# A change to a kernel

A Trainium2 kernel in Tile. Each change is traced through the code before it is run; then its result is given, and at the end why.

## The inputs

From the reference program:

~~~python
D_MODEL = 1024
BATCH = 1
SEQ = 512
DEPTH = 2
HEAD_DIM = 64
A_HEADS = 8
A_KV_HEADS = 2
B_GROUPS = ((128, 1), (512, 4), (2048, 16))
B_HEADS_PER_GROUP = 4
B_HEADS = len(B_GROUPS) * B_HEADS_PER_GROUP
GRID_W = 64
ROPE_THETA = 10000.0
Q_BLOCK = 128
N_EXPERTS = 16
N_GROUPS = 4
EXPERTS_PER_GROUP = N_EXPERTS // N_GROUPS
TOP_K = 2
D_EXPERT = 256
LN_EPS = 1e-5
RMS_EPS = 1e-6
DN_ALPHA = (2.0 * DEPTH) ** 0.25
DN_BETA = (8.0 * DEPTH) ** -0.25
A_Q = A_HEADS * HEAD_DIM
A_KV = A_KV_HEADS * HEAD_DIM
B_W = B_HEADS * HEAD_DIM
B_OUT = B_HEADS_PER_GROUP * HEAD_DIM
N_IN = A_Q + 2 * A_KV + 3 * B_W + 2 * D_MODEL
IN_SPLITS = (A_Q, A_Q + A_KV, A_Q + 2 * A_KV, A_Q + 2 * A_KV + B_W,
             A_Q + 2 * A_KV + 2 * B_W, A_Q + 2 * A_KV + 3 * B_W)
kernel_name = "hybrid_gqa_dilated_moe_encoder"
_drawn_inputs = setup_inputs
def setup_inputs(seed: int = 0) -> dict:
    key = jax.random.key(seed)
    ks = jax.random.split(key, 24)
    f32 = jnp.float32
    n = lambda k, shape, sc: jax.random.normal(k, shape, f32) * sc
    d = D_MODEL
    return {
        "x": n(ks[0], (BATCH, SEQ, d), 1.0),
        "c": n(ks[1], (BATCH, d), 1.0),
        "w_ada": n(ks[2], (DEPTH, d, 6 * d), 0.5 * d ** -0.5),
        "b_ada": n(ks[3], (DEPTH, 6 * d), 0.02),
        "w_in": n(ks[4], (DEPTH, d, N_IN), d ** -0.5),
        "q_norm_g": 1.0 + n(ks[5], (DEPTH, HEAD_DIM), 0.02),
        "k_norm_g": 1.0 + n(ks[6], (DEPTH, HEAD_DIM), 0.02),
        "w_branch_a": n(ks[7], (DEPTH, A_Q, d), A_Q ** -0.5),
        "w_branch_b": n(ks[8], (DEPTH, B_OUT, d), B_OUT ** -0.5),
        "w_out": n(ks[9], (DEPTH, d, d), DN_BETA * d ** -0.5),
        "ln1_g": 1.0 + n(ks[10], (DEPTH, d), 0.02),
        "ln1_b": n(ks[11], (DEPTH, d), 0.02),
        "w_router": n(ks[12], (d, N_EXPERTS), d ** -0.5),
        "router_bias": n(ks[13], (N_EXPERTS,), 0.01),
        "w_exp_gate": n(ks[14], (DEPTH, N_EXPERTS, d, D_EXPERT), d ** -0.5),
        "w_exp_up": n(ks[15], (DEPTH, N_EXPERTS, d, D_EXPERT), d ** -0.5),
        "w_exp_down": n(ks[16], (DEPTH, N_EXPERTS, D_EXPERT, d), DN_BETA * D_EXPERT ** -0.5),
        "ln2_g": 1.0 + n(ks[17], (DEPTH, d), 0.02),
        "ln2_b": n(ks[18], (DEPTH, d), 0.02),
    }
def setup_inputs(seed=0):
    import zlib
    import numpy as np
    out = dict(_drawn_inputs(seed))
    spreads = {}
    factors = {'b_ada': 4.042, 'q_norm_g': 25.739, 'k_norm_g': 25.245, 'router_bias': 3.338}
    for name, (base, spread) in spreads.items():
        noise = np.random.default_rng([zlib.crc32(name.encode()), seed]).standard_normal(out[name].shape)
        drawn = base * np.exp(spread * noise) if base else spread * noise
        out[name] = __import__('jax').numpy.asarray(drawn.astype(out[name].dtype))
    for name, factor in factors.items():
        out[name] = (out[name] * factor).astype(out[name].dtype)
    return out
~~~

## The kernel

This version passes the check below. Parts that the changes do not touch are left out, as marked.

~~~python
from contextlib import ExitStack
import numpy as np
import concourse.bass as bass
import concourse.tile as tile
from concourse import mybir
F32 = mybir.dt.float32
F32R = mybir.dt.float32r
BF16 = mybir.dt.bfloat16
I32 = mybir.dt.int32
AF = mybir.ActivationFunctionType
OP = mybir.AluOpType
X = mybir.AxisListType.X
PSUM = bass.MemoryType.PSUM
DRAM = bass.MemoryType.DRAM
P = 128
S = 512
D = 1024
NT = S // P
DEPTH = 2
HD = 64
NE = 16
NG = 4
CAP = 128
LIM = CAP
ALPHA = float((2.0 * DEPTH) ** 0.25)
LN_EPS = 1e-5
RMS_EPS = 1e-6
FAR = 1.0e6
NEG = -1.0e30
_COLS = {}
def constants():
    parts = []
    off = [0]
    def add(name, a):
        a = np.asarray(a, np.float32).reshape(P, -1)
        _COLS[name] = (off[0], a.shape[1])
        off[0] += a.shape[1]
        parts.append(a)
# ... lines 39 to 42 left out
    row = np.repeat(np.arange(S // 64), 64).astype(np.float32)
    col = np.tile(np.arange(64), S // 64).astype(np.float32)
    inv = (10000.0 ** (-np.arange(0, 32, 2, dtype=np.float64) / 32)).astype(np.float32)
    ang = np.concatenate([row[:, None] * inv, col[:, None] * inv], -1).astype(np.float64)
    cos = np.repeat(np.cos(ang), 2, axis=-1)
    sin = np.repeat(np.sin(ang), 2, axis=-1)
# ... lines 49 to 51 left out
    slope = np.exp2(-8.0 * np.arange(1, 13) / 12).astype(np.float32)
    def bias(g, dist, valid):
        b = -slope[4 * g:4 * g + 4, None, None] * dist[None].astype(np.float32)
        b = np.where(valid[None], b, np.float32(NEG))
        return b[[0, 2, 1, 3]].transpose(1, 0, 2)
    d0 = np.abs(np.arange(256)[None, :] - 64 - p[:, None])
    add("bias0", bias(0, d0, d0 <= 64))
    d1 = np.abs(p[None, :] - p[:, None])
    add("bias1", bias(1, 4 * d1, d1 <= 64))
    add("bias2", bias(2, 4 * d1, d1 % 4 == 0))
    add("slot0", np.tile(np.arange(NE) * CAP, (P, 1)))
    add("enc4", np.tile(4 - np.arange(16) % 4, (P, 1)))
    sel = np.zeros((P, 2, P))
    for i in range(4):
        sel[i, i % 2, (i // 2) * 64:(i // 2) * 64 + 64] = 1.0
# ... lines 67 to 69 left out
def build(tc, A, out, dbg=None):
    nc = tc.nc
    dbg = dbg or {}
    with ExitStack() as es:
        pool = lambda **k: es.enter_context(tc.tile_pool(**k))
        cst = pool(name="cst", bufs=1)
        wp = pool(name="wp", bufs=2)
        fp = pool(name="fp", bufs=NF4)
        rp = pool(name="rp", bufs=NROW)
        sp = pool(name="sp", bufs=6)
        sm = pool(name="sm", bufs=4)
        ps = pool(name="ps", bufs=1, space=PSUM)
        dr = pool(name="dr", bufs=1, space=DRAM)
        V, ACT, PE, PO, SY = nc.vector, nc.scalar, nc.tensor, nc.gpsimd, nc.sync
        def f4(name, shape, dt=F32):
            return fp.tile([P] + list(shape), dt, tag="f4", name=name)
        def sc(name, shape, dt=F32, p=P):
            return sp.tile([p] + list(shape), dt, tag="sc", name=name)
        def small(name, shape, dt=F32, bufs=4, p=P):
            return sm.tile([p] + list(shape), dt, tag=name, name=name, bufs=bufs)
        def pmm(shape, name="mm"):
            return ps.tile(shape, F32, tag="mm", name=name, bufs=3)
        def ptp(shape, name="tp", dt=F32):
            return ps.tile(shape, dt, tag="tp", name=name, bufs=2)
        def pat(shape, name="at"):
            return ps.tile(shape, F32, tag="at", name=name, bufs=3)
        def dump(name, ap, view):
            if name in dbg:
                SY.dma_start(view(dbg[name]), ap)
        csrc = A["consts"]
        ct = {}
        for n in ("ident", "ones", "tri", "cos", "sin", "bias0", "bias1", "bias2", "slot0", "enc4", "sel", "mhalf"):
            o, w = _COLS[n]
            t = cst.tile([P, w], F32, name="c_" + n)
            ACT.dma_start(t, csrc[:, o:o + w])
            ct[n] = t
        ident, ones = ct["ident"], ct["ones"]
        trib = cst.tile([P, P], BF16, name="trib")
        V.tensor_copy(trib, ct["tri"])
        oneb = cst.tile([P, P], BF16, name="oneb")
# ... lines 110 to 112 left out
        enc4 = ct["enc4"]
        selv = ct["sel"].rearrange("p (a b) -> p a b", a=2)
        mhalf = ct["mhalf"]
        cond = cst.tile([P, 8], F32, name="cond")
        craw = cst.tile([P, 8], F32, name="craw")
        ACT.dma_start(craw, A["c"].rearrange("o (k p) -> p (o k)", p=P))
        ACT.activation(cond, craw, AF.Sigmoid)
        V.tensor_mul(cond, cond, craw)
        wrt = cst.tile([P, 8, NE], F32, name="wrt")
        ACT.dma_start(wrt, A["w_router"].rearrange("(k p) e -> p k e", p=P))
        rbias = cst.tile([P, NE], F32, name="rbias")
        ACT.dma_start(rbias, A["router_bias"][None, :].to_broadcast([P, NE]))
        xbuf = dr.tile([NE * CAP, D], F32, name="xbuf")
        moddr = {(l, k): dr.tile([1, D], F32, name=f"mod{l}_{k}") for l in range(DEPTH) for k in range(6)}
        xdr = dr.tile([S, D], F32, name="xdr")
        def wraw(src, shape, name="raw"):
            raw = wp.tile([P] + shape, F32, tag="raw", name=name, bufs=NRAW)
            SY.dma_start(raw, src)
            return raw
        def wsplit(src, shape):
            raw = wraw(src, shape)
            H = wp.tile([P] + shape, F32R, tag="wH", name="wH")
            L = wp.tile([P] + shape, F32R, tag="wL", name="wL")
            a = shape[0]
            n = 2
            for i in range(n):
                s = slice(i * a // n, (i + 1) * a // n)
                ACT.copy(H[:, s], raw[:, s])
                V.tensor_sub(L[:, s], raw[:, s], H[:, s].bitcast(F32))
            return H, L
        def gemm3(o, ks, lf, rf):
            n = len(ks)
            for i, k in enumerate(ks):
                lH, lL = lf(k)
                rH, rL = rf(k)
                PE.matmul(o, lhsT=lH, rhs=rH, start=(i == 0), stop=False)
                PE.matmul(o, lhsT=lH, rhs=rL, start=False, stop=False)
                PE.matmul(o, lhsT=lL, rhs=rH, start=False, stop=(i == n - 1))
        def row_load(src):
            r = rp.tile([P, D], F32, tag="row", name="row")
            ACT.dma_start(r, src.to_broadcast([P, D]))
            return r
        def ada_acc(l, c):
            acc = sc("acc", [512])
            PO.memset(acc, 0.0)
            PO.dma_start(acc[0:1, :], A["b_ada"][l:l + 1, c * 512:(c + 1) * 512])
            for h in range(2):
                raw = wraw(A["w_ada"][l, h * 512:(h + 1) * 512, c * 512:(c + 1) * 512]
                           .rearrange("(k p) n -> p k n", p=P), [4, 512], name="araw")
                for k in range(4):
                    V.scalar_tensor_tensor(acc, raw[:, k, :], cond[:, 4 * h + k:4 * h + k + 1], acc,
                                           op0=OP.mult, op1=OP.add)
            return acc
        def ada_now(l, kind):
            r = rp.tile([P, D], F32, tag="row", name="row")
            for i in range(2):
                acc = ada_acc(l, 2 * kind + i)
                p = pmm([P, 512], "adap")
                PE.matmul(p, lhsT=ones, rhs=acc, start=True, stop=True)
                if kind in (1, 4):
                    V.tensor_scalar(r[:, i * 512:(i + 1) * 512], p, 1.0, None, op0=OP.add)
                else:
                    V.tensor_copy(r[:, i * 512:(i + 1) * 512], p)
            return r
        def ada_later(l, kind, i):
            acc = ada_acc(l, 2 * kind + i)
            p = pmm([P, 512], "adap")
            PE.matmul(p[0:1, :], lhsT=ones[:, 0:1], rhs=acc, start=True, stop=True)
            r = sc("adar", [512])
            if kind in (1, 4):
                V.tensor_scalar(r[0:1, :], p[0:1, :], 1.0, None, op0=OP.add)
            else:
                V.tensor_copy(r[0:1, :], p[0:1, :])
            PO.dma_start(moddr[l, kind][:, i * 512:(i + 1) * 512], r[0:1, :])
        def pool_rsqrt(name, src, eps, mult, n):
            r = small(name, [n])
            PO.tensor_scalar(r, src, mult, eps, op0=OP.mult, op1=OP.add)
            PO.tensor_tensor(r, r, mhalf[:, :n], op=OP.pow)
            return r
        def norm(src, name, g, b):
            st = small("st", [2, 6])
            for i in range(2):
                V.bn_stats(st[:, i, :], src[:, i * 512:(i + 1) * 512])
            mv = small("mv", [2])
            V.bn_aggr(mv, st.rearrange("p a b -> p (a b)"))
            r = pool_rsqrt("rstd", mv[:, 1:2], LN_EPS, 1.0, 1)
            n = f4(name, [D])
            V.scalar_tensor_tensor(n, src, mv[:, 0:1], g, op0=OP.subtract, op1=OP.mult)
            V.scalar_tensor_tensor(n, n, r, b, op0=OP.mult, op1=OP.add)
            return n
        def transposes(src, dst, n, w=P):
            for i in range(n):
                PE.transpose(dst[:, i, :], src(i), ident)
        def split_ps(p, H, L):
            ACT.copy(H, p)
            V.tensor_sub(L, p, H.bitcast(F32))
        def tcols(t):
            return slice(t * P, (t + 1) * P)
        def layer(l, xt):
# ... lines 212 to 220 left out
            for t in range(NT):
                n = norm(xt[t], "hn", r_sc, r_sh)
                dump(f"h{l}", n, lambda a: a[tcols(t)])
                for q in range(2):
                    p = ptp([P, 4, P])
                    transposes(lambda i: n[:, (4 * q + i) * P:(4 * q + i + 1) * P], p, 4)
                    for j in range(2):
                        split_ps(p[:, 2 * j:2 * j + 2, :], hH[2 * q + j][:, :, tcols(t)], hL[2 * q + j][:, :, tcols(t)])
            def hcol(k, s):
                return hH[k // 2][:, k % 2, s], hL[k // 2][:, k % 2, s]
            def wblk(c):
                return wsplit(w_in[:, c:c + 256].rearrange("(k p) n -> p k n", p=P), [8, 256])
            gq = small("gqk", [2, HD], bufs=2)
            ACT.dma_start(gq[:, 0, :], A["q_norm_g"][l:l + 1, :].to_broadcast([P, HD]))
            ACT.dma_start(gq[:, 1, :], A["k_norm_g"][l:l + 1, :].to_broadcast([P, HD]))
            t1 = small("t1", [2, NT, HD], bufs=1)
            t2 = small("t2", [2, NT, HD], bufs=1)
            for j in range(2):
                g = gq[:, j, :]
                V.tensor_mul(t1[:, j], cosv, g[:, None, :].to_broadcast([P, NT, HD]))
                gp = g.rearrange("p (d two) -> p d two", two=2)
                for e in range(2):
                    V.tensor_mul(t2[:, j].rearrange("p t (d two) -> p t d two", two=2)[:, :, :, e],
                                 sinv.rearrange("p t (d two) -> p t d two", two=2)[:, :, :, e],
                                 gp[:, None, :, 1 - e].to_broadcast([P, NT, 32]))
            qk = [f4(f"qk{t}", [640]) for t in range(NT)]
            vA = small("vA", [NT, P], bufs=1)
            for b in range(3):
                H, L = wblk(256 * b)
                for t in range(NT):
                    p = pmm([P, 256])
                    gemm3(p, range(8), lambda k: hcol(k, tcols(t)), lambda k: (H[:, k, :], L[:, k, :]))
                    if b < 2:
                        ACT.copy(qk[t][:, 256 * b:256 * b + 256], p)
                    else:
                        ACT.copy(qk[t][:, 512:640], p[:, 0:128])
# ... lines 257 to 291 left out
            if l == 0:
                zero = f4("zero", [D])
                PO.memset(zero, 0.0)
                for e in range(NE):
                    PO.dma_start(xbuf[e * CAP:(e + 1) * CAP, :], zero)
            aT = [f4(f"aT{i}", [2, S]) for i in range(2)]
            for pr in range(4):
                av = pat([P, S], "av")
                for e in range(2):
# ... lines 301 to 303 left out
                    pT = [rp.tile([P, 2, S], F32, tag="row", name=f"pT{i}") for i in range(2)]
# ... lines 305 to 326 left out
            if l + 1 < DEPTH:
                todo += [(l + 1, k, i) for k in (1, 0) for i in range(2)]
            def ada_step():
                if todo:
                    ada_later(*todo.pop(0))
            qB, kB, vB = [], [], []
            def perm(ap, g, b):
                if g == 0:
                    return ap[..., tcols(b)]
                return ap.rearrange("p (t c) -> p c t", c=4)[:, b, :]
            for g in range(3):
                for which, lst in ((0, qB), (1, kB)):
                    H, L = wblk(768 + 768 * which + 256 * g)
                    dst = f4(f"qkB{which}", [2, S])
                    for c in range(2):
                        p = pmm([P, S])
                        gemm3(p, range(8), lambda k: (H[:, k, c * P:(c + 1) * P], L[:, k, c * P:(c + 1) * P]),
                              lambda k: hcol(k, slice(0, S)))
                        ACT.activation(dst[:, c, :], p, AF.Copy, scale=0.125 if which == 0 else 1.0)
                    lst.append(dst)
                    ada_step()
                H, L = wblk(2304 + 256 * g)
                dst = f4("vB", [4, 256])
                dst5 = small("vB5", [256], bufs=1) if g == 0 else None
                for b in range(5 if g == 0 else 4):
                    p = pmm([P, 256])
# ... lines 353 to 356 left out
                    else:
                        m = P
                        lf = lambda k: tuple(perm(z, g, b) for z in hcol(k, slice(0, S)))
                    gemm3(p[0:m, :], range(8), lf, lambda k: (H[:, k, :], L[:, k, :]))
                    ACT.copy(dst[0:m, b, :] if b < 4 else dst5[0:m, :], p[0:m, :])
                vB.append((dst, dst5))
            biasB = [ct[f"bias{g}"].rearrange("p (i k) -> p i k", i=4) for g in range(3)]
            nmB = small("nmB", [3, NT, 4], bufs=1)
            dB = small("dB", [3, NT, 4], bufs=1)
            oB = []
            for g in range(3):
# ... lines 368 to 454 left out
            for i in range(2):
                ACT.copy(aH[i], aT[i])
                V.tensor_sub(aL[i], aT[i], aH[i].bitcast(F32))
            gates = []
            for j in range(2):
                gl = []
                for b in range(4):
                    H, L = wblk(3072 + 1024 * j + 256 * b)
                    dst = f4("gate", [2, S])
                    for c in range(2):
                        p = pmm([P, S])
                        gemm3(p, range(8), lambda k: (H[:, k, c * P:(c + 1) * P], L[:, k, c * P:(c + 1) * P]),
                              lambda k: hcol(k, slice(0, S)))
                        ACT.copy(dst[:, c, :], p)
                    gl.append(dst)
                    ada_step()
                gates.append(gl)
            for c in range(2):
                for gl in gates:
                    for b in range(2):
                        ACT.activation(gl[2 * c + b], gl[2 * c + b], AF.Sigmoid)
            mH = [f4(f"mH{i}", [2, S], F32R) for i in range(4)]
            mL = [f4(f"mL{i}", [2, S], F32R) for i in range(4)]
            wa = A["w_branch_a"][l]
            wb = A["w_branch_b"][l]
            WB = None
            for b in range(2):
                WA = wsplit(wa[:, 512 * b:512 * b + 512].rearrange("(k p) n -> p k n", p=P), [4, 512])
                WB = wsplit(wb[:, 512 * b:512 * b + 512].rearrange("(k p) n -> p k n", p=P), [2, 512])
                for c in range(4):
                    cc = slice(c * P, (c + 1) * P)
                    ch = 4 * b + c
                    pa = pmm([P, S])
                    gemm3(pa, range(4), lambda k: (WA[0][:, k, cc], WA[1][:, k, cc]),
                          lambda k: (aH[k // 2][:, k % 2, :], aL[k // 2][:, k % 2, :]))
                    pb = pmm([P, S])
                    gemm3(pb, range(2), lambda k: (WB[0][:, k, cc], WB[1][:, k, cc]),
                          lambda k: (bH[:, k, :], bL[:, k, :]))
                    ga = gates[0][ch // 2][:, ch % 2, :]
                    gb = gates[1][ch // 2][:, ch % 2, :]
                    V.tensor_mul(ga, pa, ga)
                    V.tensor_mul(gb, pb, gb)
                    PO.tensor_tensor(ga, ga, gb, op=OP.add)
# ... lines 498 to 505 left out
            for t in range(NT):
                z = f4(f"xr{t}", [D])
                ACT.dma_start(z, (A["x"][0] if l == 0 else xdr)[tcols(t), :])
                xr.append(z)
            ys = [f4(f"y{t}", [D]) for t in range(NT)]
            for b in range(4):
                cb = slice(256 * b, 256 * b + 256)
                H, L = wsplit(A["w_out"][l][:, cb].rearrange("(k p) n -> p k n", p=P), [8, 256])
                for t in range(NT):
                    p = pmm([P, 256])
                    gemm3(p, range(8), lambda k: (mH[k // 2][:, k % 2, tcols(t)], mL[k // 2][:, k % 2, tcols(t)]),
                          lambda k: (H[:, k, :], L[:, k, :]))
                    V.tensor_mul(ys[t][:, cb], p, r_g1[:, cb])
            r_sc2 = row_load(moddr[l, 4])
            r_sh2 = row_load(moddr[l, 3])
            lg = pat([P, NT, NE], "lg")
            x1, h2 = [], []
            for t in range(NT):
                V.scalar_tensor_tensor(ys[t], xr[t], ALPHA, ys[t], op0=OP.mult, op1=OP.add)
                n = norm(ys[t], "x1", r_g, r_b)
                dump(f"x1_{l}", n, lambda a: a[tcols(t)])
                x1.append(n)
                n2 = norm(n, "h2", r_sc2, r_sh2)
                dump(f"h2_{l}", n2, lambda a: a[tcols(t)])
                h2.append(n2)
                ACT.mul(n, n, ALPHA)
                hT = f4("h2T", [8, P])
                for q in range(2):
# ... lines 534 to 543 left out
            NTG = NT * NG
            g4 = lambda z: z.rearrange("p t (g e) -> p (t g) e", g=NG)
            up = lambda z: z[:, :, None].to_broadcast([P, NTG, 4])
            encv = enc4.rearrange("p (a e) -> p a e", e=4)[:, 0:1, :].to_broadcast([P, NTG, 4])
            def first_max(src, n, tag):
                m = rt(tag + "m", [n])
                V.reduce_max(m, src, axis=X)
                e = rt(tag + "e", [n, 4])
                bc = lambda z: z[:, :, None].to_broadcast([P, n, 4])
                V.tensor_tensor(e, src, bc(m), op=OP.is_equal)
                ev = enc4.rearrange("p (a e) -> p a e", e=4)[:, 0:1, :].to_broadcast([P, n, 4])
                V.tensor_mul(e, e, ev)
                r = rt(tag + "r", [n])
                V.reduce_max(r, e, axis=X)
                V.tensor_tensor(e, ev, bc(r), op=OP.is_equal)
                return m, e
# ... lines 560 to 585 left out
            cnti = small("cnti", [1], I32, bufs=1)
            V.tensor_copy(cnti, cnt)
            slot = rt("slot", [NT, NE])
            V.tensor_add(slot, posf[:, 0:NT, :], ct["slot0"][:, None, :].to_broadcast([P, NT, NE]))
            tmp = rt("tmp", [NT, NE])
            sv = rt("sv", [2, 3, NT])
            for k, o in enumerate((o1, o2)):
# ... lines 593 to 603 left out
            V.tensor_mul(gm, gt, ok)
            go = rt("go", [2, NT])
            V.tensor_sub(go, gt, gm)
            gidx = small("gidx", [2, NT], I32, bufs=1)
            V.tensor_mul(gidx, sv[:, :, 2, :], ok)
            far = rt("far", [2, NT])
            V.tensor_scalar(far, ok, -FAR, FAR, op0=OP.mult, op1=OP.add)
            sidx = small("sidx", [2, NT], I32, bufs=1)
            V.tensor_add(sidx, sv[:, :, 2, :], far)
            dump(f"gt{l}", gt, lambda a: a)
            sc_ins = []
            for t in range(NT):
                for k in range(2):
                    st = PO.indirect_dma_start(
                        out=xbuf, out_offset=bass.IndirectOffsetOnAxis(ap=sidx[:, k, t:t + 1], axis=0),
                        in_=h2[t], in_offset=None, bounds_check=NE * CAP - 1, oob_is_err=False)
                    for o in sc_ins:
                        tc.declare_no_dep(st.ins, o.ins, reason="rows are distinct")
                    sc_ins.append(st)
            r_g2 = row_load(moddr[l, 5])
            rv = nc.values_load(cnti[0:1, 0:1], min_val=0, max_val=S,
                                skip_runtime_bounds_check_because="a count of tokens")
            with tc.If(rv > LIM):
# ... lines 627 to 630 left out
                        V.tensor_copy(ovf, tmp)
                    else:
                        V.tensor_add(ovf, ovf, tmp)
                eid = small("eid", [NE], bufs=1)
                V.tensor_scalar(eid, ct["slot0"], 1.0 / CAP, None, op0=OP.mult)
                with tc.For_i(0, NE, 1) as e:
                    fg = wp.tile([P, 8, 256], F32, tag="raw", name="fg", bufs=NRAW)
                    SY.dma_start(fg, A["w_exp_gate"][l][bass.ds(e, 1)].rearrange("o (k p) n -> p (o k) n", p=P))
                    fu = wp.tile([P, 8, 256], F32, tag="raw", name="fu", bufs=NRAW)
                    SY.dma_start(fu, A["w_exp_up"][l][bass.ds(e, 1)].rearrange("o (k p) n -> p (o k) n", p=P))
                    fd = wp.tile([P, 2, D], F32, tag="raw", name="fd", bufs=NRAW)
                    SY.dma_start(fd, A["w_exp_down"][l][bass.ds(e, 1)].rearrange("o (k p) n -> p (o k) n", p=P))
                    for t in range(NT):
                        xT = f4("fxT", [8, P])
                        for q in range(2):
                            p = ptp([P, 4, P])
                            transposes(lambda i: h2[t][:, (4 * q + i) * P:(4 * q + i + 1) * P], p, 4)
                            V.tensor_copy(xT[:, 4 * q:4 * q + 4, :], p)
                        pg = pmm([P, 256])
                        pu = pmm([P, 256])
# ... lines 651 to 669 left out
                    sh = small("ovs", [NT, NE], bufs=1)
                    V.tensor_copy(sh[:, :, 0:NE - 1], ovf[:, :, 1:NE])
                    V.tensor_copy(ovf[:, :, 0:NE - 1], sh[:, :, 0:NE - 1])
            yb = dr.tile([NE * CAP, D], F32, name=f"ybuf{l}")
            for e in range(NE):
                es_ = slice(e * CAP, (e + 1) * CAP)
                xe = f4("xe", [D])
                PO.dma_start(xe, xbuf[es_, :]) if False else ACT.dma_start(xe, xbuf[es_, :])
                xH = f4("xH", [8, P], F32R)
                xL = f4("xL", [8, P], F32R)
                for q in range(2):
                    p = ptp([P, 4, P])
                    transposes(lambda i: xe[:, (4 * q + i) * P:(4 * q + i + 1) * P], p, 4)
                    split_ps(p, xH[:, 4 * q:4 * q + 4, :], xL[:, 4 * q:4 * q + 4, :])
                pp = []
                for w in ("w_exp_gate", "w_exp_up"):
                    H, L = wsplit(A[w][l, e].rearrange("(k p) n -> p k n", p=P), [8, 256])
                    p = pmm([P, 256])
                    gemm3(p, range(8), lambda k: (xH[:, k, :], xL[:, k, :]), lambda k: (H[:, k, :], L[:, k, :]))
                    pp.append(p)
                a = sc("ea", [256])
                ACT.activation(a, pp[0], AF.Silu)
                V.tensor_mul(a, a, pp[1])
                p = ptp([P, 2, P])
                transposes(lambda i: a[:, i * P:(i + 1) * P], p, 2)
                eH = sc("eH", [2, P], F32R)
                eL = sc("eL", [2, P], F32R)
                split_ps(p, eH, eL)
                H, L = wsplit(A["w_exp_down"][l, e].rearrange("(k p) n -> p k n", p=P), [2, D])
                ye = f4("ye", [D])
                for j in range(2):
                    js = slice(512 * j, 512 * j + 512)
                    p = pmm([P, 512])
                    gemm3(p, range(2), lambda k: (eH[:, k, :], eL[:, k, :]), lambda k: (H[:, k, js], L[:, k, js]))
                    ACT.copy(ye[:, js], p)
                st = ACT.dma_start(yb[es_, :], ye)
            r_g = row_load(A["ln2_g"][l:l + 1, :])
            r_b = row_load(A["ln2_b"][l:l + 1, :])
            xo = []
            for t in range(NT):
                yk = []
                for k in range(2):
                    yg = f4(f"yg{k}", [D])
                    PO.indirect_dma_start(
                        out=yg, out_offset=None, in_=yb,
                        in_offset=bass.IndirectOffsetOnAxis(ap=gidx[:, k, t:t + 1], axis=0))
                    yk.append(yg)
                ACT.mul(yk[0], yk[0], gm[:, 0, t:t + 1])
                V.scalar_tensor_tensor(yk[0], yk[1], gm[:, 1, t:t + 1], yk[0], op0=OP.mult, op1=OP.add)
                dump(f"ffn{l}", yk[0], lambda a: a[tcols(t)])
# ... lines 720 to 732 left out
            xt.append(z)
        for l in range(DEPTH):
            xt = layer(l, xt)
NF4 = 22
NROW = 5
NRAW = 3
_INS = ["x", "c", "w_ada", "b_ada", "w_in", "q_norm_g", "k_norm_g", "w_branch_a", "w_branch_b", "w_out",
        "ln1_g", "ln1_b", "w_router", "router_bias", "w_exp_gate", "w_exp_up", "w_exp_down", "ln2_g", "ln2_b"]
def kernel(**inputs):
    import concourse.bacc as bacc
    from concourse.bass_utils import run_bass_kernel_spmd
    nc = bacc.Bacc("TRN2", target_bir_lowering=False, num_devices=1)
    arrays, A = {}, {}
    for name in _INS:
        a = np.ascontiguousarray(inputs[name])
        arrays[f"in_{name}"] = a
        A[name] = nc.dram_tensor(f"in_{name}", a.shape, mybir.dt.from_np(a.dtype), kind="ExternalInput").ap()
    a = constants()
    arrays["in_consts"] = a
    A["consts"] = nc.dram_tensor("in_consts", a.shape, F32, kind="ExternalInput").ap()
    out = nc.dram_tensor("out_0", (1, S, D), F32, kind="ExternalOutput").ap()
    with tile.TileContext(nc) as tc:
        build(tc, A, out)
    r = run_bass_kernel_spmd(nc, [arrays], core_ids=[0])
    return r.results[0]["out_0"]
~~~

## The check

Each version is built for the chip and then run in the instruction-level simulator with its race detector on. The run must end, and the outputs must be finite and agree with the reference within bounds. A version can fail by a data race, a semaphore race, a deadlock, NaN or inf, wrong values, a read of memory that it has not written, or a refusal by the build. The simulator fills memory that was never written with NaN and refuses most reads of bytes that still belong to an earlier tile. Tile gives a tile its slot at its first write; tiles of one tag take their slots in the order in which the code first writes them, while other ready work may be reordered; a deadlock over slots is found when the kernel is built.

## Change 1, to the kernel above

~~~diff
--- before.py
+++ after.py
@@ -59,7 +59,8 @@
     d1 = np.abs(p[None, :] - p[:, None])
     add("bias1", bias(1, 4 * d1, d1 <= 64))
     add("bias2", bias(2, 4 * d1, d1 % 4 == 0))
-    add("slot0", np.tile(np.arange(NE) * CAP, (P, 1)))
+    add("eid", np.tile(np.arange(NE), (P, 1)))
+    add("tokv", np.stack([2 * (np.arange(NT)[None, :] * P + p[:, None]) + k for k in range(2)], 1))
     add("enc4", np.tile(4 - np.arange(16) % 4, (P, 1)))
     sel = np.zeros((P, 2, P))
     for i in range(4):
@@ -76,13 +77,16 @@
         wp = pool(name="wp", bufs=2)
         fp = pool(name="fp", bufs=NF4)
         rp = pool(name="rp", bufs=NROW)
-        sp = pool(name="sp", bufs=6)
+        ep = pool(name="ep", bufs=NE8)
+        sp = pool(name="sp", bufs=5)
         sm = pool(name="sm", bufs=4)
         ps = pool(name="ps", bufs=1, space=PSUM)
         dr = pool(name="dr", bufs=1, space=DRAM)
         V, ACT, PE, PO, SY = nc.vector, nc.scalar, nc.tensor, nc.gpsimd, nc.sync
         def f4(name, shape, dt=F32):
             return fp.tile([P] + list(shape), dt, tag="f4", name=name)
+        def e8(name, shape, dt=F32):
+            return ep.tile([P] + list(shape), dt, tag="e8", name=name)
         def sc(name, shape, dt=F32, p=P):
             return sp.tile([p] + list(shape), dt, tag="sc", name=name)
         def small(name, shape, dt=F32, bufs=4, p=P):
@@ -98,7 +102,7 @@
                 SY.dma_start(view(dbg[name]), ap)
         csrc = A["consts"]
         ct = {}
-        for n in ("ident", "ones", "tri", "cos", "sin", "bias0", "bias1", "bias2", "slot0", "enc4", "sel", "mhalf"):
+        for n in ("ident", "ones", "tri", "cos", "sin", "eid", "tokv", "enc4", "sel", "mhalf"):
             o, w = _COLS[n]
             t = cst.tile([P, w], F32, name="c_" + n)
             ACT.dma_start(t, csrc[:, o:o + w])
@@ -113,6 +117,10 @@
         enc4 = ct["enc4"]
         selv = ct["sel"].rearrange("p (a b) -> p a b", a=2)
         mhalf = ct["mhalf"]
+        tokv = cst.tile([P, 2, NT], I32, name="tokv")
+        V.tensor_copy(tokv, ct["tokv"].rearrange("p (k t) -> p k t", k=2))
+        farv = cst.tile([P, NE], I32, name="farv")
+        V.memset(farv, 1 << 20)
         cond = cst.tile([P, 8], F32, name="cond")
         craw = cst.tile([P, 8], F32, name="craw")
         ACT.dma_start(craw, A["c"].rearrange("o (k p) -> p (o k)", p=P))
@@ -122,24 +130,32 @@
         ACT.dma_start(wrt, A["w_router"].rearrange("(k p) e -> p k e", p=P))
         rbias = cst.tile([P, NE], F32, name="rbias")
         ACT.dma_start(rbias, A["router_bias"][None, :].to_broadcast([P, NE]))
-        xbuf = dr.tile([NE * CAP, D], F32, name="xbuf")
+        y2 = dr.tile([2 * S, D], F32, name="y2")
         moddr = {(l, k): dr.tile([1, D], F32, name=f"mod{l}_{k}") for l in range(DEPTH) for k in range(6)}
         xdr = dr.tile([S, D], F32, name="xdr")
         def wraw(src, shape, name="raw"):
             raw = wp.tile([P] + shape, F32, tag="raw", name=name, bufs=NRAW)
             SY.dma_start(raw, src)
             return raw
-        def wsplit(src, shape):
+        def wsplit(src, shape, big=False):
             raw = wraw(src, shape)
-            H = wp.tile([P] + shape, F32R, tag="wH", name="wH")
-            L = wp.tile([P] + shape, F32R, tag="wL", name="wL")
             a = shape[0]
-            n = 2
-            for i in range(n):
-                s = slice(i * a // n, (i + 1) * a // n)
-                ACT.copy(H[:, s], raw[:, s])
-                V.tensor_sub(L[:, s], raw[:, s], H[:, s].bitcast(F32))
-            return H, L
+            h = a // 2
+            hs = []
+            if big:
+                Hb = e8("wHb", shape, F32R)
+                Lb = e8("wLb", shape, F32R)
+            for i in range(2):
+                s = slice(i * h, (i + 1) * h)
+                if big:
+                    H, L = Hb[:, s], Lb[:, s]
+                else:
+                    H = wp.tile([P, h] + shape[1:], F32R, tag="wH", name="wH", bufs=NWH)
+                    L = wp.tile([P, h] + shape[1:], F32R, tag="wL", name="wL", bufs=NWH)
+                ACT.copy(H, raw[:, s])
+                V.tensor_sub(L, raw[:, s], H.bitcast(F32))
+                hs.append((H, L))
+            return lambda k, c: tuple(z[:, k % h, c] for z in hs[k // h])
         def gemm3(o, ks, lf, rf):
             n = len(ks)
             for i, k in enumerate(ks):
@@ -233,8 +249,8 @@
             gq = small("gqk", [2, HD], bufs=2)
             ACT.dma_start(gq[:, 0, :], A["q_norm_g"][l:l + 1, :].to_broadcast([P, HD]))
             ACT.dma_start(gq[:, 1, :], A["k_norm_g"][l:l + 1, :].to_broadcast([P, HD]))
-            t1 = small("t1", [2, NT, HD], bufs=1)
-            t2 = small("t2", [2, NT, HD], bufs=1)
+            t12 = f4("t12", [2, 2, NT, HD])
+            t1, t2 = t12[:, 0], t12[:, 1]
             for j in range(2):
                 g = gq[:, j, :]
                 V.tensor_mul(t1[:, j], cosv, g[:, None, :].to_broadcast([P, NT, HD]))
@@ -244,12 +260,12 @@
                                  sinv.rearrange("p t (d two) -> p t d two", two=2)[:, :, :, e],
                                  gp[:, None, :, 1 - e].to_broadcast([P, NT, 32]))
             qk = [f4(f"qk{t}", [640]) for t in range(NT)]
-            vA = small("vA", [NT, P], bufs=1)
+            vA = f4("vA", [NT, P])
             for b in range(3):
-                H, L = wblk(256 * b)
+                W = wblk(256 * b)
                 for t in range(NT):
                     p = pmm([P, 256])
-                    gemm3(p, range(8), lambda k: hcol(k, tcols(t)), lambda k: (H[:, k, :], L[:, k, :]))
+                    gemm3(p, range(8), lambda k: hcol(k, tcols(t)), lambda k: W(k, slice(0, 256)))
                     if b < 2:
                         ACT.copy(qk[t][:, 256 * b:256 * b + 256], p)
                     else:
@@ -292,8 +308,8 @@
             if l == 0:
                 zero = f4("zero", [D])
                 PO.memset(zero, 0.0)
-                for e in range(NE):
-                    PO.dma_start(xbuf[e * CAP:(e + 1) * CAP, :], zero)
+                for e in range(2 * NT):
+                    PO.dma_start(y2[e * P:(e + 1) * P, :], zero)
             aT = [f4(f"aT{i}", [2, S]) for i in range(2)]
             for pr in range(4):
                 av = pat([P, S], "av")
@@ -335,17 +351,18 @@
                     return ap[..., tcols(b)]
                 return ap.rearrange("p (t c) -> p c t", c=4)[:, b, :]
             for g in range(3):
+                qkb = e8("qkB", [4, S])
                 for which, lst in ((0, qB), (1, kB)):
-                    H, L = wblk(768 + 768 * which + 256 * g)
-                    dst = f4(f"qkB{which}", [2, S])
+                    W = wblk(768 + 768 * which + 256 * g)
+                    dst = qkb[:, 2 * which:2 * which + 2, :]
                     for c in range(2):
                         p = pmm([P, S])
-                        gemm3(p, range(8), lambda k: (H[:, k, c * P:(c + 1) * P], L[:, k, c * P:(c + 1) * P]),
+                        gemm3(p, range(8), lambda k: W(k, slice(c * P, (c + 1) * P)),
                               lambda k: hcol(k, slice(0, S)))
                         ACT.activation(dst[:, c, :], p, AF.Copy, scale=0.125 if which == 0 else 1.0)
                     lst.append(dst)
                     ada_step()
-                H, L = wblk(2304 + 256 * g)
+                W = wblk(2304 + 256 * g)
                 dst = f4("vB", [4, 256])
                 dst5 = small("vB5", [256], bufs=1) if g == 0 else None
                 for b in range(5 if g == 0 else 4):
@@ -357,10 +374,15 @@
                     else:
                         m = P
                         lf = lambda k: tuple(perm(z, g, b) for z in hcol(k, slice(0, S)))
-                    gemm3(p[0:m, :], range(8), lf, lambda k: (H[:, k, :], L[:, k, :]))
+                    gemm3(p[0:m, :], range(8), lf, lambda k: W(k, slice(0, 256)))
                     ACT.copy(dst[0:m, b, :] if b < 4 else dst5[0:m, :], p[0:m, :])
                 vB.append((dst, dst5))
-            biasB = [ct[f"bias{g}"].rearrange("p (i k) -> p i k", i=4) for g in range(3)]
+            biasB = []
+            for g in range(3):
+                o, w = _COLS[f"bias{g}"]
+                bt = rp.tile([P, w], F32, tag="row", name="biasB")
+                ACT.dma_start(bt, csrc[:, o:o + w])
+                biasB.append(bt.rearrange("p (i k) -> p i k", i=4))
             nmB = small("nmB", [3, NT, 4], bufs=1)
             dB = small("dB", [3, NT, 4], bufs=1)
             oB = []
@@ -456,23 +478,19 @@
                 ACT.copy(aH[i], aT[i])
                 V.tensor_sub(aL[i], aT[i], aH[i].bitcast(F32))
             gates = []
-            for j in range(2):
-                gl = []
-                for b in range(4):
-                    H, L = wblk(3072 + 1024 * j + 256 * b)
-                    dst = f4("gate", [2, S])
+            for j in range(4):
+                dst = e8("gate", [4, S])
+                for b in range(2):
+                    W = wblk(3072 + 512 * j + 256 * b)
                     for c in range(2):
                         p = pmm([P, S])
-                        gemm3(p, range(8), lambda k: (H[:, k, c * P:(c + 1) * P], L[:, k, c * P:(c + 1) * P]),
-                              lambda k: hcol(k, slice(0, S)))
-                        ACT.copy(dst[:, c, :], p)
-                    gl.append(dst)
+                        gemm3(p, range(8), lambda k: W(k, slice(c * P, (c + 1) * P)), lambda k: hcol(k, slice(0, S)))
+                        ACT.copy(dst[:, 2 * b + c, :], p)
                     ada_step()
-                gates.append(gl)
-            for c in range(2):
-                for gl in gates:
-                    for b in range(2):
-                        ACT.activation(gl[2 * c + b], gl[2 * c + b], AF.Sigmoid)
+                gates.append(dst)
+            for j in (0, 2, 1, 3):
+                for b in range(2):
+                    ACT.activation(gates[j][:, 2 * b:2 * b + 2], gates[j][:, 2 * b:2 * b + 2], AF.Sigmoid)
             mH = [f4(f"mH{i}", [2, S], F32R) for i in range(4)]
             mL = [f4(f"mL{i}", [2, S], F32R) for i in range(4)]
             wa = A["w_branch_a"][l]
@@ -485,13 +503,13 @@
                     cc = slice(c * P, (c + 1) * P)
                     ch = 4 * b + c
                     pa = pmm([P, S])
-                    gemm3(pa, range(4), lambda k: (WA[0][:, k, cc], WA[1][:, k, cc]),
+                    gemm3(pa, range(4), lambda k: WA(k, cc),
                           lambda k: (aH[k // 2][:, k % 2, :], aL[k // 2][:, k % 2, :]))
                     pb = pmm([P, S])
-                    gemm3(pb, range(2), lambda k: (WB[0][:, k, cc], WB[1][:, k, cc]),
+                    gemm3(pb, range(2), lambda k: WB(k, cc),
                           lambda k: (bH[:, k, :], bL[:, k, :]))
-                    ga = gates[0][ch // 2][:, ch % 2, :]
-                    gb = gates[1][ch // 2][:, ch % 2, :]
+                    ga = gates[ch // 4][:, ch % 4, :]
+                    gb = gates[2 + ch // 4][:, ch % 4, :]
                     V.tensor_mul(ga, pa, ga)
                     V.tensor_mul(gb, pb, gb)
                     PO.tensor_tensor(ga, ga, gb, op=OP.add)
@@ -506,28 +524,30 @@
             for t in range(NT):
                 z = f4(f"xr{t}", [D])
                 ACT.dma_start(z, (A["x"][0] if l == 0 else xdr)[tcols(t), :])
+                ACT.mul(z, z, ALPHA)
                 xr.append(z)
-            ys = [f4(f"y{t}", [D]) for t in range(NT)]
-            for b in range(4):
-                cb = slice(256 * b, 256 * b + 256)
-                H, L = wsplit(A["w_out"][l][:, cb].rearrange("(k p) n -> p k n", p=P), [8, 256])
-                for t in range(NT):
-                    p = pmm([P, 256])
-                    gemm3(p, range(8), lambda k: (mH[k // 2][:, k % 2, tcols(t)], mL[k // 2][:, k % 2, tcols(t)]),
-                          lambda k: (H[:, k, :], L[:, k, :]))
-                    V.tensor_mul(ys[t][:, cb], p, r_g1[:, cb])
+            WO = [wsplit(A["w_out"][l][:, 256 * b:256 * b + 256].rearrange("(k p) n -> p k n", p=P), [8, 256], big=(b >= 2))
+                  for b in range(4)]
             r_sc2 = row_load(moddr[l, 4])
             r_sh2 = row_load(moddr[l, 3])
             lg = pat([P, NT, NE], "lg")
-            x1, h2 = [], []
+            h2d = dr.tile([S, D], F32, name=f"h2d{l}")
+            x1 = []
             for t in range(NT):
-                V.scalar_tensor_tensor(ys[t], xr[t], ALPHA, ys[t], op0=OP.mult, op1=OP.add)
-                n = norm(ys[t], "x1", r_g, r_b)
+                for b in range(4):
+                    cb = slice(256 * b, 256 * b + 256)
+                    p = pmm([P, 256])
+                    gemm3(p, range(8), lambda k: (mH[k // 2][:, k % 2, tcols(t)], mL[k // 2][:, k % 2, tcols(t)]),
+                          lambda k: WO[b](k, slice(0, 256)))
+                    y = sc("mix", [256])
+                    V.tensor_mul(y, p, r_g1[:, cb])
+                    V.tensor_add(xr[t][:, cb], xr[t][:, cb], y)
+                n = norm(xr[t], "x1", r_g, r_b)
                 dump(f"x1_{l}", n, lambda a: a[tcols(t)])
                 x1.append(n)
                 n2 = norm(n, "h2", r_sc2, r_sh2)
                 dump(f"h2_{l}", n2, lambda a: a[tcols(t)])
-                h2.append(n2)
+                SY.dma_start(h2d[tcols(t), :], n2)
                 ACT.mul(n, n, ALPHA)
                 hT = f4("h2T", [8, P])
                 for q in range(2):
@@ -586,7 +606,8 @@
             cnti = small("cnti", [1], I32, bufs=1)
             V.tensor_copy(cnti, cnt)
             slot = rt("slot", [NT, NE])
-            V.tensor_add(slot, posf[:, 0:NT, :], ct["slot0"][:, None, :].to_broadcast([P, NT, NE]))
+            for t in range(NT):
+                V.scalar_tensor_tensor(slot[:, t], posf[:, t, :], float(NE), ct["eid"], op0=OP.mult, op1=OP.add)
             tmp = rt("tmp", [NT, NE])
             sv = rt("sv", [2, 3, NT])
             for k, o in enumerate((o1, o2)):
@@ -604,22 +625,26 @@
             V.tensor_mul(gm, gt, ok)
             go = rt("go", [2, NT])
             V.tensor_sub(go, gt, gm)
-            gidx = small("gidx", [2, NT], I32, bufs=1)
-            V.tensor_mul(gidx, sv[:, :, 2, :], ok)
             far = rt("far", [2, NT])
             V.tensor_scalar(far, ok, -FAR, FAR, op0=OP.mult, op1=OP.add)
             sidx = small("sidx", [2, NT], I32, bufs=1)
             V.tensor_add(sidx, sv[:, :, 2, :], far)
-            dump(f"gt{l}", gt, lambda a: a)
+            sdr = dr.tile([CAP * NE, 1], I32, name=f"slots{l}")
+            sdv = sdr.rearrange("(p e) o -> p (e o)", e=NE)
+            PO.dma_start(sdv, farv)
             sc_ins = []
             for t in range(NT):
                 for k in range(2):
                     st = PO.indirect_dma_start(
-                        out=xbuf, out_offset=bass.IndirectOffsetOnAxis(ap=sidx[:, k, t:t + 1], axis=0),
-                        in_=h2[t], in_offset=None, bounds_check=NE * CAP - 1, oob_is_err=False)
+                        out=sdr, out_offset=bass.IndirectOffsetOnAxis(ap=sidx[:, k, t:t + 1], axis=0),
+                        in_=tokv[:, k, t:t + 1], in_offset=None, bounds_check=NE * CAP - 1, oob_is_err=False)
                     for o in sc_ins:
-                        tc.declare_no_dep(st.ins, o.ins, reason="rows are distinct")
+                        tc.declare_no_dep(st.ins, o.ins, reason="slots are distinct")
                     sc_ins.append(st)
+            vidx = small("vidx", [NE], I32, bufs=1)
+            PO.dma_start(vidx, sdv)
+            tidx = small("tidx", [NE], I32, bufs=1)
+            V.tensor_scalar(tidx, vidx, 1, None, op0=OP.logical_shift_right)
             r_g2 = row_load(moddr[l, 5])
             rv = nc.values_load(cnti[0:1, 0:1], min_val=0, max_val=S,
                                 skip_runtime_bounds_check_because="a count of tokens")
@@ -631,8 +656,6 @@
                         V.tensor_copy(ovf, tmp)
                     else:
                         V.tensor_add(ovf, ovf, tmp)
-                eid = small("eid", [NE], bufs=1)
-                V.tensor_scalar(eid, ct["slot0"], 1.0 / CAP, None, op0=OP.mult)
                 with tc.For_i(0, NE, 1) as e:
                     fg = wp.tile([P, 8, 256], F32, tag="raw", name="fg", bufs=NRAW)
                     SY.dma_start(fg, A["w_exp_gate"][l][bass.ds(e, 1)].rearrange("o (k p) n -> p (o k) n", p=P))
@@ -641,10 +664,12 @@
                     fd = wp.tile([P, 2, D], F32, tag="raw", name="fd", bufs=NRAW)
                     SY.dma_start(fd, A["w_exp_down"][l][bass.ds(e, 1)].rearrange("o (k p) n -> p (o k) n", p=P))
                     for t in range(NT):
+                        xe = f4("fx", [D])
+                        SY.dma_start(xe, h2d[tcols(t), :])
                         xT = f4("fxT", [8, P])
                         for q in range(2):
                             p = ptp([P, 4, P])
-                            transposes(lambda i: h2[t][:, (4 * q + i) * P:(4 * q + i + 1) * P], p, 4)
+                            transposes(lambda i: xe[:, (4 * q + i) * P:(4 * q + i + 1) * P], p, 4)
                             V.tensor_copy(xT[:, 4 * q:4 * q + 4, :], p)
                         pg = pmm([P, 256])
                         pu = pmm([P, 256])
@@ -670,11 +695,14 @@
                     sh = small("ovs", [NT, NE], bufs=1)
                     V.tensor_copy(sh[:, :, 0:NE - 1], ovf[:, :, 1:NE])
                     V.tensor_copy(ovf[:, :, 0:NE - 1], sh[:, :, 0:NE - 1])
-            yb = dr.tile([NE * CAP, D], F32, name=f"ybuf{l}")
+            y_ins = []
             for e in range(NE):
-                es_ = slice(e * CAP, (e + 1) * CAP)
                 xe = f4("xe", [D])
-                PO.dma_start(xe, xbuf[es_, :]) if False else ACT.dma_start(xe, xbuf[es_, :])
+                PO.memset(xe, 0.0)
+                PO.indirect_dma_start(
+                    out=xe, out_offset=None, in_=h2d,
+                    in_offset=bass.IndirectOffsetOnAxis(ap=tidx[:, e:e + 1], axis=0),
+                    bounds_check=S - 1, oob_is_err=False)
                 xH = f4("xH", [8, P], F32R)
                 xL = f4("xL", [8, P], F32R)
                 for q in range(2):
@@ -683,10 +711,11 @@
                     split_ps(p, xH[:, 4 * q:4 * q + 4, :], xL[:, 4 * q:4 * q + 4, :])
                 pp = []
                 for w in ("w_exp_gate", "w_exp_up"):
-                    H, L = wsplit(A[w][l, e].rearrange("(k p) n -> p k n", p=P), [8, 256])
+                    W = wsplit(A[w][l, e].rearrange("(k p) n -> p k n", p=P), [8, 256])
                     p = pmm([P, 256])
-                    gemm3(p, range(8), lambda k: (xH[:, k, :], xL[:, k, :]), lambda k: (H[:, k, :], L[:, k, :]))
+                    gemm3(p, range(8), lambda k: (xH[:, k, :], xL[:, k, :]), lambda k: W(k, slice(0, 256)))
                     pp.append(p)
+                W = wsplit(A["w_exp_down"][l, e].rearrange("(k p) n -> p k n", p=P), [2, D], big=True)
                 a = sc("ea", [256])
                 ACT.activation(a, pp[0], AF.Silu)
                 V.tensor_mul(a, a, pp[1])
@@ -695,25 +724,25 @@
                 eH = sc("eH", [2, P], F32R)
                 eL = sc("eL", [2, P], F32R)
                 split_ps(p, eH, eL)
-                H, L = wsplit(A["w_exp_down"][l, e].rearrange("(k p) n -> p k n", p=P), [2, D])
                 ye = f4("ye", [D])
                 for j in range(2):
                     js = slice(512 * j, 512 * j + 512)
                     p = pmm([P, 512])
-                    gemm3(p, range(2), lambda k: (eH[:, k, :], eL[:, k, :]), lambda k: (H[:, k, js], L[:, k, js]))
+                    gemm3(p, range(2), lambda k: (eH[:, k, :], eL[:, k, :]), lambda k: W(k, js))
                     ACT.copy(ye[:, js], p)
-                st = ACT.dma_start(yb[es_, :], ye)
+                st = PO.indirect_dma_start(
+                    out=y2, out_offset=bass.IndirectOffsetOnAxis(ap=vidx[:, e:e + 1], axis=0),
+                    in_=ye, in_offset=None, bounds_check=2 * S - 1, oob_is_err=False)
+                for o in y_ins:
+                    tc.declare_no_dep(st.ins, o.ins, reason="rows are distinct")
+                y_ins.append(st)
             r_g = row_load(A["ln2_g"][l:l + 1, :])
             r_b = row_load(A["ln2_b"][l:l + 1, :])
             xo = []
             for t in range(NT):
-                yk = []
-                for k in range(2):
-                    yg = f4(f"yg{k}", [D])
-                    PO.indirect_dma_start(
-                        out=yg, out_offset=None, in_=yb,
-                        in_offset=bass.IndirectOffsetOnAxis(ap=gidx[:, k, t:t + 1], axis=0))
-                    yk.append(yg)
+                yk2 = e8("yk", [2, D])
+                SY.dma_start(yk2, y2[t * 2 * P:(t + 1) * 2 * P, :].rearrange("(p k) d -> p k d", k=2))
+                yk = [yk2[:, 0, :], yk2[:, 1, :]]
                 ACT.mul(yk[0], yk[0], gm[:, 0, t:t + 1])
                 V.scalar_tensor_tensor(yk[0], yk[1], gm[:, 1, t:t + 1], yk[0], op0=OP.mult, op1=OP.add)
                 dump(f"ffn{l}", yk[0], lambda a: a[tcols(t)])
@@ -733,9 +762,11 @@
             xt.append(z)
         for l in range(DEPTH):
             xt = layer(l, xt)
-NF4 = 22
+NF4 = 17
+NE8 = 4
 NROW = 5
 NRAW = 3
+NWH = 4
 _INS = ["x", "c", "w_ada", "b_ada", "w_in", "q_norm_g", "k_norm_g", "w_branch_a", "w_branch_b", "w_out",
         "ln1_g", "ln1_b", "w_router", "router_bias", "w_exp_gate", "w_exp_up", "w_exp_down", "ln2_g", "ln2_b"]
 def kernel(**inputs):
~~~

### Trace

1. The hunks, in order.
   - Constants: `slot0` goes; `eid` (16 columns) and `tokv` (8 columns) come.
   - Pools: `ep` with tag "e8" and `NE8` slots; `sp` 6 to 5.
   - Const loads: the three bias tables leave `cst`; `tokv` and `farv` become int32 tiles.
   - DRAM: `xbuf` goes, `y2` [1024, 1024] comes.
   - `wsplit`: halves in tags "wH"/"wL" (4 slots), or "e8" if `big`; it returns a lambda.
   - `t12` and `vA` move to "f4"; `zero` fills `y2`.
   - `qkB` and the gates go to "e8"; `biasB` to "row".
   - The w_out loop has t outermost, with four weight blocks held.
   - `h2d` in DRAM, slot table `sdr`, `vidx`, `tidx`; overflow path reads `h2d`.
   - Experts gather from `h2d` and scatter to `y2`; the combine reads `y2` plainly.
   - `NF4` 22 to 17.

2. Constants. `p[:, None]` and `p[None, :]` show that `p` has one axis of 128. Each stacked array is [128, 4], so axis 1 gives [128, 2, 4] and 8 columns, matching `rearrange("p (k t) -> p k t", k=2)`. Token 128t+p and choice k give 2·token+k: 0 first, 1023 last. Conversion to int32 is exact. The tiles `c_tokv` and `tokv` have different names. `farv` is 1048576, written by VectorE into int32 SBUF, before its DMA read.

3. Space. f4 is 17 slots against 22: −20480 bytes. e8 is 4 slots of 8192: +32768. `sp` loses 2048. `t1`, `t2` and `vA` leave `sm`: −6144. The biases leave `cst`: 4096+2048+2048 = −8192. wH and wL were 2 slots of 8192 each and are 4 of 4096 each: equal. The net is −4096 before a few hundred bytes of small tiles. PSUM tags are unchanged. No space fault.

4. Does `wsplit` return the right halves? For [8, 256], h=4: k=0 gives half 0 row 0, k=5 half 1 row 1, k=7 half 1 row 3. For [2, 512], h=1: k=1 gives half 1 row 0. For `big`, the views `Hb[:, s]` are indexed again by `k % h`, inside the half. `hs` and `h` are locals of each call, so each lambda keeps its own. In the experts `W` is rebound, but gemm3 calls it before the rebinding. The down weights are bound after the loop over gate and up. This mapping is sound.

5. Slots of wH. WA and WB take 2+2 = 4. In w_out, blocks 0 and 1 take 2+2 = 4, blocks 2 and 3 take 4 e8 tiles. Can all four blocks be resident? The e8 slots then belong to the gates, whose readers are all written earlier in the code and need nothing from w_out. They release, and WO fills exactly 4+4. Until the t loop ends no other wH or e8 tile is written. In the experts gate and up use 4 wH halves and down 2 e8 tiles. No cycle.

6. e8 through the rest. Three `qkB` tiles occupy slots 0 to 2; gate 0 takes slot 3; gate 1 waits for attention group 0, written before it. `yk` [2, 1024] is 8192 bytes and rotates after the last down weights. Closed by write order.

7. Gate indices. Column 3072+512j+256b+128c is stored at `gates[j][:, 2b+c]`. Channel ch of the first branch reads `gates[ch // 4][:, ch % 4]`: ch=0 gives j=0, index 0; ch=5 gives j=1, index 1, column 3072+640; ch=7 index 3. The second branch starts at j=2, column 4096. Eight `ada_step` calls remain.

8. Rows. `biasB` holds three of five "row" slots, each at most 4096 bytes, during branch B. How many row tiles its attention uses is in lines left out. Later `r_g1`, `r_g`, `r_b`, `r_sc2` and `r_sh2` are all live in the t loop: five of five. `r_g2` comes after it. That fits exactly.

9. f4 at 17. In branch A: hH and hL of eight (if f4, left out), `t12`, `vA` and four qk make 14; the temporaries are left out. In the gate stage the gates no longer hold eight f4 slots, against five fewer slots. In the w_out loop mH and mL are 8, xr 4, then x1, h2 and h2T: 15. At t=3: 8 + xr 1 + x1 4 + h2 + h2T = 15. The printed stages fit; the unprinted ones cannot be counted.

10. w_out arithmetic. xr is scaled by ALPHA once on ScalarE, then `y = p * r_g1` is added per 256 columns. All four blocks are added before `norm(xr[t])`. This is the former sum. The product reads one PSUM operand and one SBUF operand, which VectorE may take by the Trainium skill's PSUM page; the add reads SBUF only.

11. Slot table. `slot = posf*16 + eid`; address pos·16+e viewed as `(p e) o -> p (e o)` gives partition pos, column e. Largest valid: 127·16+15 = 2047, equal to `NE * CAP - 1`. A rejected entry gains 1e6, exact in fp32, and is dropped. Every table word is filled by `PO.dma_start(sdv, farv)` before the scatters, through the same `sdr` tile, so unused words read 1048576. Each (pos, e) pair has one owner, so `declare_no_dep` between scatters removes only orders between distinct words. The fill and the read of `vidx` keep their tracked orders.

12. Is `tidx` legal? VectorE shifts int32 right by one: 2·token+k gives token; 1048576 gives 524288 > 511. The Trainium skill's page on DVE scalar operands states that logical shifts are exact on the 32-bit lane and an immediate is a raw pattern there; `1` is given as an integer.

13. Gather. `PO.memset(xe, 0.0)` covers all partitions before the gather skips empty slots, so no row is unwritten. The memset and the gather are both writes of `xe`, which Tile orders. `h2d` rows 0 to 511 are all written by `SY.dma_start(h2d[tcols(t), :], n2)`. Each layer has its own `h2d{l}` and `slots{l}`.

14. Scatter and combine. Experts write row 2·token+k of `y2`; sentinel rows exceed 1023 and drop. Rows are distinct over e. Could the combine read an unwritten row? At layer 0 eight fills of 128 rows cover all 1024; at layer 1 an overflow row holds an earlier finite value. `gm = gt * ok` multiplies it by 0. Row 256t+2p+k is what `(p k) d -> p k d` reads, that is token 128t+p. The fills and the read are not exempted from ordering, nor are layer 1's scatters against layer 0's reads.

15. Overflow block. `xe` comes from `h2d`, complete by then, on the sync queue, into f4; the experts' `xe` rebinding is later. `eid` loses its tile there; its readers, if any, lie in lines left out, and no printed line reads it.

16. Weighing. No certain fault is found. The riskiest new access is the combine's read of `y2`, closed by the zero fill at layer 0 and the tracked dependencies. The remaining risk is a slot deadlock in "f4" or "row" within unprinted attention lines. The forecast is a pass.

Verdict before the run: it passes the check (chance of passing: 72 in 100).

### Result

The version passed the check.

## Why change 1 passed

A near version was refused by the build:

~~~text
ValueError: Not enough space for pool "sp" with 12.5 kb per partition, max_allocated=0 in MemoryType.SB. There was 9.90625 kb per partition left
  Pool allocated at kernel.py:75
  line 781, in kernel: build(tc, A, out)
  line 74, in build: with ExitStack() as es:
~~~

From that version to this one:

~~~diff
--- before.py
+++ after.py
@@ -103,5 +103,5 @@
         csrc = A["consts"]
         ct = {}
-        for n in ("ident", "ones", "tri", "cos", "sin", "bias0", "bias1", "bias2", "eid", "tokv", "enc4", "sel", "mhalf"):
+        for n in ("ident", "ones", "tri", "cos", "sin", "eid", "tokv", "enc4", "sel", "mhalf"):
             o, w = _COLS[n]
             t = cst.tile([P, w], F32, name="c_" + n)
@@ -250,6 +250,6 @@
             ACT.dma_start(gq[:, 0, :], A["q_norm_g"][l:l + 1, :].to_broadcast([P, HD]))
             ACT.dma_start(gq[:, 1, :], A["k_norm_g"][l:l + 1, :].to_broadcast([P, HD]))
-            t1 = small("t1", [2, NT, HD], bufs=1)
-            t2 = small("t2", [2, NT, HD], bufs=1)
+            t12 = f4("t12", [2, 2, NT, HD])
+            t1, t2 = t12[:, 0], t12[:, 1]
             for j in range(2):
                 g = gq[:, j, :]
@@ -261,5 +261,5 @@
                                  gp[:, None, :, 1 - e].to_broadcast([P, NT, 32]))
             qk = [f4(f"qk{t}", [640]) for t in range(NT)]
-            vA = small("vA", [NT, P], bufs=1)
+            vA = f4("vA", [NT, P])
             for b in range(3):
                 W = wblk(256 * b)
@@ -378,5 +378,10 @@
                     ACT.copy(dst[0:m, b, :] if b < 4 else dst5[0:m, :], p[0:m, :])
                 vB.append((dst, dst5))
-            biasB = [ct[f"bias{g}"].rearrange("p (i k) -> p i k", i=4) for g in range(3)]
+            biasB = []
+            for g in range(3):
+                o, w = _COLS[f"bias{g}"]
+                bt = rp.tile([P, w], F32, tag="row", name="biasB")
+                ACT.dma_start(bt, csrc[:, o:o + w])
+                biasB.append(bt.rearrange("p (i k) -> p i k", i=4))
             nmB = small("nmB", [3, NT, 4], bufs=1)
             dB = small("dB", [3, NT, 4], bufs=1)
@@ -762,5 +767,5 @@
 NROW = 5
 NRAW = 3
-NWH = 5
+NWH = 4
 _INS = ["x", "c", "w_ada", "b_ada", "w_in", "q_norm_g", "k_norm_g", "w_branch_a", "w_branch_b", "w_out",
         "ln1_g", "ln1_b", "w_router", "router_bias", "w_exp_gate", "w_exp_up", "w_exp_down", "ln2_g", "ln2_b"]
~~~

The change could most easily have broken on SBUF space. The new "e8" tag adds 4 slots of 8192 bytes, 32768 per partition, while `NF4 = 17` returns 5 × 4096 = 20480. The message gives the rule: a pool that does not fit in what is left is refused. The near version was refused at "sp", which needed 12.5 kb with 9.90625 left, 2.59375 kb short.

The differing lines free more than that:
- Dropping the three bias tables from the constant loop frees 4096 + 2048 + 2048 = 8192 bytes of `cst`. They now pass through existing "row" slots, three of `NROW = 5`.
- `NWH = 4` instead of 5 frees one 4096-byte slot in each of "wH" and "wL", 8192 in all.
- `t12` and `vA` in existing "f4" slots free 4096 + 2048 = 6144 bytes of `sm`.

Together that is 22528 bytes, of which 16384 are in pools that the code opens before "sp". The pool "sm" is opened after it, and the message does not show what "sm" would still have lacked. Which of these would suffice alone was not run.

Four slots per weight tag also suffice for write order. WO blocks 0 and 1 take four halves; `big=(b >= 2)` sends blocks 2 and 3 to the four e8 slots, whose gate readers are written earlier. On values, `y2` is zero-filled at layer 0, so its plain read meets no unwritten row.

On a chip. No chip run of this version is shown, and a pass in the simulator leaves that open.

The trace in hindsight. The forecast was right. Step 3 decided the space question and steps 5, 6 and 14 the rest.

Step 3 is false at "`sp` loses 2048": the message's 12.5 kb for 5 slots makes a slot 2560 bytes, so the pool loses 2560. "The net is −4096" then becomes −20480 + 32768 − 2560 − 6144 − 8192 = −4608; the conclusion stands.

Steps 8 and 9 left the "row" and "f4" counts in unprinted attention lines open, and step 15 the readers of `eid`; the pass settles that none of them fails in the build or the simulated run.

To carry over. When a change adds a pool tag to a nearly full SBUF, total slots times largest tile for every tag of every pool, unprinted tiles included, and then check that each tag whose slots were cut still holds all tiles live at once.
